# A change to a kernel

A Trainium2 kernel in Tile. Each change is traced through the code before it is run; then its result is given, and at the end why.

## The reference

~~~python
import jax, jax.numpy as jnp
from jax import lax
import numpy as np
D_MODEL = 2048
BATCH = 1
SEQ = 256
DEPTH = 1
GRID_W = 64
GM_GROUPS = 8
GM_HEAD = 128
GM_WIDTH = GM_GROUPS * GM_HEAD
CHUNK = 128
NA_HEADS = 16
NA_HEAD_DIM = 64
NA_WIDTH = NA_HEADS * NA_HEAD_DIM
NA_KR = 8
NA_KC = 16
N_BRANCH = 2
IN_COLS = 2 * GM_WIDTH + 3 * NA_WIDTH + N_BRANCH * D_MODEL
D_FF = 5504
CONV_W = 3
RMS_EPS = 1e-6
LN_EPS = 1e-5
NEG_INF = -1e30
kernel_name = "hybrid_gmlp_natten_convffn_encoder"
def rms_norm(x, g):
    xf = x.astype(jnp.float32)
    y = xf * lax.rsqrt(jnp.mean(xf * xf, axis=-1, keepdims=True) + RMS_EPS)
    return (y * g.astype(jnp.float32)).astype(x.dtype)
def gmlp_branch(uv, ln_g, ln_b, w_s, b_s):
    b, t, _ = uv.shape
    uv = jax.nn.gelu(uv)
    u, v = jnp.split(uv, 2, axis=-1)
    vf = v.astype(jnp.float32)
    mu = jnp.mean(vf, axis=-1, keepdims=True)
    var = jnp.mean(jnp.square(vf - mu), axis=-1, keepdims=True)
    v = ((vf - mu) * lax.rsqrt(var + LN_EPS) * ln_g.astype(jnp.float32)
         + ln_b.astype(jnp.float32)).astype(u.dtype)
    v = v.reshape(b, t // CHUNK, CHUNK, GM_GROUPS, GM_HEAD)
    mixed = jnp.einsum('gpq,bnqgc->bnpgc', w_s, v) + b_s.T[None, None, :, :, None]
    return u * mixed.reshape(b, t, GM_WIDTH)
def neighbourhood_attn(q, k, v, rpb):
    b, t, _ = q.shape
    rows = t // GRID_W
    kr = min(NA_KR, rows)
    def to_grid(z):
        return z.reshape(b, rows, GRID_W, NA_HEADS, NA_HEAD_DIM).transpose(0, 3, 1, 2, 4)
    qg, kg, vg = to_grid(q), to_grid(k), to_grid(v)
    r = jnp.arange(rows)
    row_start = jnp.clip(r - kr // 2, 0, rows - kr)
    row_idx = row_start[:, None] + jnp.arange(kr)[None, :]
    k_blk = kg[:, :, row_idx]
    v_blk = vg[:, :, row_idx]
    c = jnp.arange(GRID_W)
    col_start = jnp.clip(c - NA_KC // 2, 0, GRID_W - NA_KC)
    in_win = (c[None, :] >= col_start[:, None]) & (c[None, :] < col_start[:, None] + NA_KC)
    dr_i = (row_idx - r[:, None]) + (NA_KR - 1)
    dc_i = jnp.clip(c[None, :] - c[:, None], -(NA_KC - 1), NA_KC - 1) + (NA_KC - 1)
    bias = rpb.astype(jnp.float32)[:, dr_i[:, None, :, None], dc_i[None, :, None, :]]
    bias = jnp.where(in_win[None, None, :, None, :], bias, NEG_INF)
    scale = NA_HEAD_DIM ** -0.5
    s = jnp.einsum('bhrcd,bhrikd->bhrcik', qg.astype(jnp.float32),
                   k_blk.astype(jnp.float32)) * scale + bias[None]
    p = jax.nn.softmax(s.reshape(b, NA_HEADS, rows, GRID_W, kr * GRID_W), axis=-1)
    p = p.reshape(b, NA_HEADS, rows, GRID_W, kr, GRID_W)
    o = jnp.einsum('bhrcik,bhrikd->bhrcd', p, v_blk.astype(jnp.float32))
    return o.transpose(0, 2, 3, 1, 4).reshape(b, t, NA_WIDTH).astype(q.dtype)
def mixer_block(x, g_norm, w_in, ln_g, ln_b, w_s, b_s, rpb, w_branch, w_out):
    h = rms_norm(x, g_norm)
    proj = h @ w_in
    uv, qkv, gates = jnp.split(proj, [2 * GM_WIDTH, 2 * GM_WIDTH + 3 * NA_WIDTH], axis=-1)
    q, k, v = jnp.split(qkv, 3, axis=-1)
    y_a = gmlp_branch(uv, ln_g, ln_b, w_s, b_s)
    y_b = neighbourhood_attn(q, k, v, rpb)
    g_a, g_b = jnp.split(jax.nn.sigmoid(gates), 2, axis=-1)
    merged = g_a * (y_a @ w_branch[:GM_WIDTH]) + g_b * (y_b @ w_branch[GM_WIDTH:])
    return x + merged @ w_out
def conv_ffn(x, g_norm, w_up, conv_k, conv_b, w_down):
    h = rms_norm(x, g_norm)
    up = h @ w_up
    t = up.shape[1]
    pad = jnp.pad(up, ((0, 0), (1, 1), (0, 0)))
    up = (pad[:, :t] * conv_k[0] + pad[:, 1:t + 1] * conv_k[1]
          + pad[:, 2:t + 2] * conv_k[2] + conv_b)
    gate, val = jnp.split(up, 2, axis=-1)
    return x + (jax.nn.silu(gate) * val) @ w_down
def setup_inputs(seed: int = 0) -> dict:
    key = jax.random.key(seed)
    ks = jax.random.split(key, 17)
    f32 = jnp.float32
    n = lambda k, s: jax.random.normal(k, s, f32)
    return {
        "x": n(ks[0], (BATCH, SEQ, D_MODEL)),
        "norm_mix": 1.0 + 0.1 * n(ks[1], (DEPTH, D_MODEL)),
        "w_in": n(ks[2], (DEPTH, D_MODEL, IN_COLS)) * D_MODEL ** -0.5,
        "gm_ln_g": 1.0 + 0.1 * n(ks[3], (DEPTH, GM_WIDTH)),
        "gm_ln_b": 0.01 * n(ks[4], (DEPTH, GM_WIDTH)),
        "gm_w_s": n(ks[5], (DEPTH, GM_GROUPS, CHUNK, CHUNK)) * CHUNK ** -0.5,
        "gm_b_s": 1.0 + 0.1 * n(ks[6], (DEPTH, GM_GROUPS, CHUNK)),
        "na_rpb": 0.5 * n(ks[7], (DEPTH, NA_HEADS, 2 * NA_KR - 1, 2 * NA_KC - 1)),
        "w_branch": n(ks[8], (DEPTH, GM_WIDTH + NA_WIDTH, D_MODEL)) * GM_WIDTH ** -0.5,
        "w_out": n(ks[9], (DEPTH, D_MODEL, D_MODEL)) * D_MODEL ** -0.5,
        "norm_ffn": 1.0 + 0.1 * n(ks[10], (DEPTH, D_MODEL)),
        "w_up": n(ks[11], (DEPTH, D_MODEL, 2 * D_FF)) * D_MODEL ** -0.5,
        "conv_k": n(ks[12], (DEPTH, CONV_W, 2 * D_FF)) * CONV_W ** -0.5,
        "conv_b": 0.01 * n(ks[13], (DEPTH, 2 * D_FF)),
        "w_down": n(ks[14], (DEPTH, D_FF, D_MODEL)) * D_FF ** -0.5,
        "norm_final": 1.0 + 0.1 * n(ks[15], (D_MODEL,)),
    }
def reference(x, norm_mix, w_in, gm_ln_g, gm_ln_b, gm_w_s, gm_b_s, na_rpb, w_branch, w_out,
              norm_ffn, w_up, conv_k, conv_b, w_down, norm_final):
    for l in range(DEPTH):
        x = mixer_block(x, norm_mix[l], w_in[l], gm_ln_g[l], gm_ln_b[l], gm_w_s[l], gm_b_s[l],
                        na_rpb[l], w_branch[l], w_out[l])
        x = conv_ffn(x, norm_ffn[l], w_up[l], conv_k[l], conv_b[l], w_down[l])
    return rms_norm(x, norm_final)
_drawn_inputs = setup_inputs
def setup_inputs(seed=0):
    import zlib
    import numpy as np
    out = dict(_drawn_inputs(seed))
    spreads = {}
    factors = {'gm_ln_b': 8.0, 'conv_b': 8.0}
    for name, (base, spread) in spreads.items():
        noise = np.random.default_rng([zlib.crc32(name.encode()), seed]).standard_normal(out[name].shape)
        drawn = base * np.exp(spread * noise) if base else spread * noise
        out[name] = __import__('jax').numpy.asarray(drawn.astype(out[name].dtype))
    for name, factor in factors.items():
        out[name] = (out[name] * factor).astype(out[name].dtype)
    return out
~~~

## The kernel

This version passes the check below. Parts that the changes do not touch are left out, as marked.

~~~python
from contextlib import ExitStack
import concourse.bass as bass
import concourse.tile as tile
from concourse import mybir
from concourse._compat import with_exitstack
from concourse.masks import make_identity
F32 = mybir.dt.float32
BF16 = mybir.dt.bfloat16
F32R = mybir.dt.float32r
AF = mybir.ActivationFunctionType
OP = mybir.AluOpType
AX = mybir.AxisListType
PSUM = bass.MemoryType.PSUM
T = 256
D = 2048
NT = T // 128
KD = D // 128
GMW = 1024
GMG = 8
HEADS = 16
NAW = 1024
DFF = 5504
NF = DFF // 128
IN_COLS = 2 * GMW + 3 * NAW + 2 * D
U0, V0, Q0, K0, VA0, GA0, GB0 = 0, 1024, 2048, 3072, 4096, 5120, 7168
RPB_R, RPB_C = 15, 31
NEG = -1e30
ROWS = T // 64
NBLK = 4
WIN = 32
WIN0 = (0, 8, 24, 32)
HPG = 4
RUN = (ROWS - 1) * RPB_C + WIN
RMS_EPS = 1e-6
LN_EPS = 1e-5
LOAD_AHEAD = 5
SPLIT_AHEAD = 3
WAKE = 9
V_QUADS, V_ORDER = ((5,), (0, 1, 6, 7, 8, 9, 10, 11, 12, 13, 2, 3, 4, 5, 14, 15))
VA_QUADS, VA_ORDER = ((2, 4, 6), (6, 7, 0, 1, 2, 3, 10, 11, 4, 5, 14, 15, 12, 13, 8, 9))
X_TURN = ((0, 0), (3, 1), (4, 2), (5, 3), (1, 4), (2, 5), (6, 6), (7, 9))
SPLIT_TO = (2, 4, 4, 7, 8, 8, 11, 12, 12)
STATS_AT, NORM_AT, LN_AT, LATE_AT, ATTN_AT = ((7, 8, 10, 11, 13, 14, 15, 16), 17, 31, 33, 2)
LOAD_ROWS, LOAD_WS, LOAD_LN, LOAD_LATE = ((8, 11, 14, 17), 30, (24, 26, 28), 20)
GELU_AT = (21, 18)
X_SUMS = ((1, 5, 6), (2, 12, 13), (6, 18, 19))
GATE_KEPT, GATE_MADE = (1, 2, 6), (0, 3, 4)
GATE_QUADS = ((0, 1, 2, 4, 5, 6),) * 2
GATE_ORDER = ((2, 3, 0, 1, 4, 5, 10, 11, 12, 13, 6, 7, 8, 9, 14, 15), (8, 9, 6, 7, 12, 13, 14, 15, 2, 3, 0, 1, 4, 5, 10, 11))
GATE_SPLIT = ({0: (2, 4, 3), 3: (1, 2, 1)}, {3: (2, 2, 2), 0: (4, 2, 1)})
GATE_TILES = (0, 1, 2, 0, 1, 2, 2, 1, 0)
GATE_FIRST = (40, (44, 46, 48, 48), (49, 51))
GATE_JOB = (3, (6, 6, 7, 7), (9, 12))
GATE_SUMS = ((0, 38, 40, "y4", "y5"), (3, 39, 40, "y6", "y7"))
GATE_LATE, Y_LATE, TURN_LATE = 7, 44, 2
KEEP_AT = (22, 25, 29)
OUT_PAIRS = (0, 1, 2, 3, 4)
OUT_SUMS = (1, 3, 6, 9, 13)
OUT_QUADS = ((1, 2, 3, 4, 5),) * 2
OUT_ORDER = ((10, 11, 0, 1, 6, 7, 2, 3, 8, 9, 4, 5, 12, 13, 14, 15),) * 2
OUT_SET = 3
OUT_JOB = (10, (15, 15, 15, 15), (17, 20))
OUT_SPLIT = ({3: (16, 14), 4: (5, 5)}, {3: (12, 10), 4: (12, 10)})
TURN_X2 = (13, 1)
# ... lines 65 to 77 stand in the diff
@with_exitstack
def trunk_kernel(ctx, tc, x, x_t, vecs, w_in, ln_g, ln_b, w_st, b_s, rpb, w_branch, w_out, w_up, w_down,
                 norm_final, out):
    nc = tc.nc
    ctx.enter_context(tc.manual_schedule())
    def pool(name, side="left", bufs=1, space=None):
        kw = {} if space is None else {"space": space}
        st = ExitStack()
        p = st.enter_context(tc.tile_pool(name=name, bufs=bufs, side=side, reuse_waits="tile", **kw))
        return p, st
    def keep(name, side="left", bufs=1, space=None):
        p, st = pool(name, side, bufs, space)
        ctx.push(st)
        return p
    psum = keep("psum", bufs=8, space=PSUM)
    const = keep("const")
    wpool = keep("weights")
    tmp = keep("tmp")
    hpool = keep("hT")
    turns, turns_st = pool("turns")
    turns = {"p": turns}
    ypool, y_st = pool("yT", "right")
    junk = tmp.tile([128, 512], F32, name="junk")
    def bank():
        return psum.tile([128, 512], F32, name="bank")
    pieces = []
    def plan(src, row0, nk, blocks):
        first = len(pieces)
        for k in range(0, nk, 2):
            pieces.append((src, row0 + k * 128, min(2, nk - k), blocks, 128 * src.shape[-1]))
        return first
    def plan_wide(src, row0, order, c0):
        first = len(pieces)
        for k in order:
            pieces.append((src, row0 + k * 128, 2, (c0, 512, 1, 0), 512))
        return first
    raw, split_t = {}, {}
    whole, units, halved = {}, {}, set()
    n_loaded = [0]
    n_split = [0]
    def load_to(n):
        while n_loaded[0] < min(n, len(pieces)):
            i = n_loaded[0]
            n_loaded[0] += 1
            if i in preload:
                for f in preload[i]:
                    f()
            src, r0, kn, (c0, cn, nb, cs), step = pieces[i]
            if i in halved:
                kn = 1
            w = wpool.tile([128, 2, 512], F32, name="wraw", bufs=LOAD_AHEAD)
            ld = src.shape[-1]
            if i == 0:
                for k in range(kn):
                    nc.sync.dma_start(w[:, k, :cn], src[r0:r0 + 128, c0 + k * step:c0 + k * step + cn])
            elif nb == 1:
                nc.sync.dma_start(
                    w[:, :kn, :cn],
                    bass.AP(tensor=src.tensor, offset=src.offset + r0 * ld + c0,
                            ap=[[ld, 128], [step, kn], [1, cn]]))
            else:
                for b in range(nb):
                    nc.sync.dma_start(
                        w[:, :kn, b * cn:(b + 1) * cn],
                        bass.AP(tensor=src.tensor, offset=src.offset + r0 * ld + c0 + b * cs,
                                ap=[[ld, 128], [step, kn], [1, cn]]))
            raw[i] = w
            if i in whole:
                whole[i] = w
    def split_to(n):
        while n_split[0] < min(n, len(pieces)):
            i = n_split[0]
            n_split[0] += 1
            src, r0, kn, (c0, cn, nb, cs), step = pieces[i]
            w = raw.pop(i)
            if i == len(pieces) - 1:
                h, l = (ff["twice"].tile([128, 2, 512], F32R, name=n) for n in ("h13", "l13"))
            else:
                h = wpool.tile([128, 2, 512], F32R, name="whi", bufs=SPLIT_AHEAD + 1)
                l = wpool.tile([128, 2, 512], F32R, name="wlo", bufs=SPLIT_AHEAD + 1)
# ... lines 158 to 175 left out
    def at(i, f):
        tasks.setdefault(i, []).append(f)
# ... lines 178 to 230 left out
    def run_group(g, by_block=0):
# ... lines 232 to 235 left out
        for i in range(n0, n1 - by_block):
            begin(i)
            h, l = split_t.pop(i)
            if ps is None:
# ... lines 240 to 280 left out
    def sum_acts_at(i, j, box, pair, room, name, early=False):
# ... lines 282 to 316 left out
    def weight_sums(i, box, room, halves=False):
# ... lines 318 to 340 left out
    def run_wide(g, tail=0):
# ... lines 342 to 357 left out
        for i in range(n0, n1 - tail):
            begin(i)
            q, r = divmod(i - n0, 2)
            if C is None and q in quads:
                c = [bank() for _ in range(8)]
                P, C = [c[0], c[3], c[5], c[4]], [c[1:3], c[6:]]
            elif C is None:
# ... lines 365 to 373 left out
            if r == 0:
                if P is None:
# ... lines 376 to 461 left out
    def split_pair(p, dsts, gs):
        for kk in range(2):
            nc.scalar.activation(dsts[kk][:, 0, :], p[:, kk * T:(kk + 1) * T], AF.Copy,
                                 scale=1.0 if gs is None else gs[:, kk:kk + 1])
        for kk in range(2):
            hi, lo, v = dsts[kk][:, 0, :].bitcast(F32), dsts[kk][:, 1, :], p[:, kk * T:(kk + 1) * T]
            if gs is None:
# ... lines 469 to 496 left out
    def open_y():
# ... lines 498 to 505 left out
        at(Y_LATE, rest)
# ... lines 507 to 536 left out
    def ln_stats():
# ... lines 538 to 544 left out
        box = {}
        def squares(t):
            for c in range(2):
                nc.scalar.activation(junk, gm_pool["v"][t][:, c * 512:(c + 1) * 512], AF.Square,
                                     bias=nm[:, t:t + 1], accum_out=s4[:, t, c:c + 1])
# ... lines 550 to 553 left out
        def normal(t):
            v = gm_pool["v"][t]
            nc.scalar.activation(v, v, AF.Identity, scale=box["r"][:, t:t + 1], bias=nr[:, t:t + 1])
# ... lines 557 to 606 left out
    at_pool = {}
    def ev_va_sums(P, i):
        def go():
            va = at_pool["va"] = [first_room(n, F32) for n in ("t13", "t24")]
            at_pool["va4"] = [[v[:, c] for c in range(2)] for v in va]
            post_sums(P, at_pool["va4"], junk)
        at(i + 1, go)
    def ev_va(ps, i):
        add_sums(ps, at_pool["va4"])
        va = at_pool["va"]
# ... lines 617 to 619 left out
        def windows(r):
            for b in range(NBLK):
                c0 = (r % 2) * 64 + WIN0[b]
                nc.gpsimd.dma_start(at_pool["v"][r * WIN:(r + 1) * WIN, b, :],
# ... lines 624 to 632 left out
    def ev_qk(j):
        def done(ps, i):
# ... lines 635 to 638 left out
            def spread():
                rb = st1["rb"]
                q = at_pool["p"].tile([128, 2, T], F32, name="qp")
# ... lines 642 to 645 left out
                at_pool["qk", j] = (q, a)
# ... lines 647 to 649 left out
    def bias_start(i, g):
        A = at_pool["p"]
        runs = []
        def load(b, r):
# ... lines 654 to 661 left out
        def keep_window(b):
            t, half = divmod(b, 2)
            own = slice(half * 64, (half + 1) * 64)
            bias = at_pool["bias", g][own, t]
# ... lines 666 to 670 left out
            def select(dst, src, n, side):
                sign, base, k0, k1 = side
                nc.gpsimd.affine_select(out=dst[:, :, k0:k1], in_=src[:, :, k0:k1] if src is dst else src,
                                        pattern=[[0, n], [4 * sign, k1 - k0]], compare_op=OP.is_ge, fill=NEG,
                                        base=base + 4 * sign * k0, channel_multiplier=sign)
            for h in range(HPG):
                run = runs[t][own, h]
                select(bias[:, 2 * (h % 2) + h // 2].rearrange("p (i k) -> p i k", k=WIN),
                       bass.AP(tensor=run.tensor, offset=run.offset, ap=[run.ap[0], [RPB_C, ROWS], [1, WIN]]),
                       ROWS, sides[0])
            m = bias.rearrange("p h (i k) -> p (h i) k", k=WIN)
            select(m, m, HPG * ROWS, sides[1])
        def mask(t):
            if t == 0:
                at_pool["bias", g] = A.tile([128, NT, HPG, 128], F32, name="bias")
            for b in (2 * t, 2 * t + 1):
                keep_window(b)
        for n in range(NBLK * ROWS):
            at(i + n // 4, lambda n=n: load(*divmod(n, ROWS)))
        for t in range(NT):
            at(i + 6 + t, lambda t=t: mask(t))
    def attend(j, i):
        A = at_pool["p"]
        box = {}
        last = HEADS // 4 - 1
        def scores():
            q, a = at_pool.pop(("qk", j))
# ... lines 698 to 708 left out
            sc = A.tile([128, 2, NT, 256], F32, name="sc")
            bias = at_pool["bias", j].rearrange("p t (s m) n -> p s t (m n)", s=2)
            for s in range(2):
                nc.vector.scalar_tensor_tensor(sc[:, s], pp[s].rearrange("p (t n) -> p t n", t=NT), 0.125,
                                               bias[:, s], op0=OP.mult, op1=OP.add)
            mx = const.tile([128, 8], F32, name="mx", bufs=2)
            sm = const.tile([128, 8], F32, name="sm", bufs=2)
            w = sc.rearrange("p s t (m n) -> p (s t m) n", m=2)
# ... lines 717 to 720 left out
        def soft(ns):
            w, mx, sm = box["p"], box["mx"], box["sm"]
            for n in ns:
                nc.scalar.activation(w[:, n], w[:, n], AF.Exp, bias=mx[:, n:n + 1], accum_out=sm[:, n:n + 1])
# ... lines 725 to 738 left out
        def apply():
            pT = box["pT"]
            pp = bank()
            for m in range(2):
                for b in range(NBLK):
                    for s in range(2):
                        h, q = 4 * j + 2 * m + s, (b % 2) * 64
                        nc.tensor.matmul(pp[s * 64:(s + 1) * 64, m * T + b * 64:m * T + (b + 1) * 64],
                                         at_pool["v"][:, b, h * 64:(h + 1) * 64],
                                         pT[:, 4 * s + 2 * (b // 2) + m, q:q + 64],
                                         start=True, stop=True, skip_group_check=True)
            at_pool["done"] = at_pool.get("done", 0) + 2
# ... lines 751 to 754 left out
        def point():
            if j > 1:
                at_pool["apply", j - 2]()
            if j:
                at_pool["turn", j - 1]()
            scores()
        def behind():
            at_pool["apply", j - 1]()
            turn()
        at_pool["turn", j], at_pool["apply", j] = turn, apply
# ... lines 765 to 801 left out
    def ev_branch(br, j):
        def done(ps, i):
# ... lines 804 to 806 left out
            if br == 1:
# ... lines 808 to 813 left out
                at(i + 1 if j == 3 else g_m2[0][1] + TURN_LATE if j == 1 else i + 2, lambda: turn_m(j))
# ... lines 815 to 905 left out
    def ev_up(f0, nb):
        def done(ps, i):
# ... lines 908 to 916 left out
            def conv(b):
                c = []
                for u, ch in ((a[b], f0 + b), (a[n + b], NF + f0 + b)):
                    nc.vector.tensor_mul(u, u, rs["rb"])
                    v = ff["p"].tile([128, T], F32, name="tc", bufs=4)
                    nc.scalar.activation(v, u, AF.Identity, scale=ck[:, 1, ch:ch + 1], bias=ck[:, 3, ch:ch + 1])
# ... lines 923 to 929 left out
            def gate(b, g, v):
# ... lines 931 to 934 left out
                if b and (f0 // 2 in ff["kept"] or f0 // 2 in DOWN_LATE):
# ... lines 936 to 940 left out
            def sums_split():
                w = own["w"]
                if f0 // 2 in DOWN_LATE:
# ... lines 944 to 964 left out
    def square_columns(t, j, v=None):
        nc.scalar.activation(junk, columns_of(t, j) if v is None else v, AF.Square, accum_out=fin["ss"][:, t, j:j + 1])
# ... lines 967 to 969 left out
    def ev_down(ps, i):
# ... lines 971 to 976 left out
        def columns(j):
            for t in range(NT):
                at(i + SCALE_AT[2 * j + t], lambda t=t: scale_columns(t, j))
            at(i + SCALE_AT[2 * j + 1] + 3, fin["load"])
# ... lines 981 to 987 left out
    def finish(ps, t, c):
# ... lines 989 to 1012 left out
        nc.scalar.activation(q, ss, AF.Sqrt, scale=1.0 / D, bias=pt)
# ... lines 1014 to 1020 left out
        def scale(c0, c1, u=None):
            w = v[:, c0:c1]
            nc.vector.tensor_scalar(w, w if u is None else u, both, None, op0=OP.mult)
# ... lines 1024 to 1043 left out
    w_br, w_o, w_u, w_d = w_branch[0], w_out[0], w_up[0], w_down[0]
# ... lines 1045 to 1073 left out
    g_kept, x_kept = {}, {}
# ... lines 1075 to 1084 left out
    def kept_sums(pair, box):
# ... lines 1086 to 1091 left out
        o = sums_room(f"s{n}", F32R)
        nc.sync.dma_start(o.bitcast(F32), x_kept[pair])
        box["s"] = sums_of(o)
        gate_held[n] = pair, box["s"]
    g_gw = [wide(w_in2, 0, GATE_ORDER[br], (GA0, GB0)[br] + 1024, xt, GATE_QUADS[br], sums_room,
                 (ev_gate_sums(br), ev_gate_wide(br)), stored=kept_sums, lead=(2, 4)[br], behind=((), (0,))[br],
                 split=(GATE_SPLIT[br], split_read(g_kept, br, lambda pair, name: sums_room("k" + name, F32R), nc.sync)))
            for br in range(2)]
    g_m2 = [g_branch(br, j) for j in (2, 3) for br in range(2)]
    out_room = {n: f"h{m}" for m, n in enumerate(("s0", "s1", "s2", "s3", "h13", "l13", "h24", "l24"))}
    def out_sums_room(name, dt):
        if name in ("s0", "s1", "s2", "s3"):
            return hpool.tile([128, 2, 512], dt, name=out_room[name])
        return sums_room("l24" if name == "f" else name, dt)
    def split_ahead(src, kept, room, high, queue, pair, g, c0, load_at, adds, splits, later, raw=None, last=False):
        box = {}
        def load():
            w = box["w"] = (at_pool[raw] if raw else room()).tile([128, 4, 512], F32, name="tw")
            ld = src.shape[-1]
            queue.dma_start(w, bass.AP(tensor=src.tensor, offset=src.offset + pair * 256 * ld + c0,
                                           ap=[[ld, 128], [128 * ld, 2], [1, 1024]]))
        def add(d, a, b):
            w = box["w"]
            nc.vector.tensor_add(w[:, d], w[:, a], w[:, b])
        def split(c):
            w = box["w"][:, c:c + 2]
            h = box[c] = room().tile([128, 2, 512], F32R, name=high(c))
            nc.scalar.activation(h, w, AF.Copy)
            nc.vector.tensor_sub(w.bitcast(F32R), w, h.bitcast(F32))
        def write(c, n):
            for dst, v in zip(kept[pair, g][n], (box[c].bitcast(F32), box["w"][:, c:c + 2])):
                queue.dma_start(dst, v)
        at(load_at, load)
        for i, (d, a, b) in zip(adds, ((0, 0, 1), (1, 1, 3), (3, 0, 3), (2, 2, 3))):
            if last:
                at(i - 1, lambda i=i, d=d, a=a, b=b: at(i, lambda: add(d, a, b)))
            else:
                at(i, lambda d=d, a=a, b=b: add(d, a, b))
        for i, c, name in zip(splits, (0, 2), ("13", "24")):
            at(i, lambda c=c: split(c))
            at(i + later, lambda c=c, name=name: write(c, name))
    def split_rows(name, pair, g):
        return {m: [dram.tile([128, 2, 512], F32, name=f"{name}_{h}{m}_{pair}_{g}") for h in "hl"]
                for m in ("13", "24")}
    def out_split_tile(pair, name):
        if pair == OUT_SET:
            return hpool.tile([128, 2, 512], F32R, name=out_room[name])
        return rs["twice"].tile([128, 2, 512], F32R, name=name)
    t_kept = {}
    g_o = [wide(w_o, 0, OUT_ORDER[g], g * 1024, lambda k: mg["mT"][k], OUT_QUADS[g], sums_room,
                (ev_sums(2 * g, sums_room), ev_out(g)), m_sums, split=(OUT_SPLIT[g], split_read(t_kept, g, out_split_tile)), late=g == 0) for g in range(2)]
    dram = keep("dram", space=bass.MemoryType.DRAM)
    for n, (pair, g) in enumerate((pair, g) for g in range(2) for pair in OUT_SPLIT[g]):
        t_kept[pair, g] = split_rows("out", pair, g)
        i = g_at[2 * n][1]
        split_ahead(w_o, t_kept, lambda: at_pool["jobs"], lambda c: f"th{c}", nc.sync, pair, g, g * 1024, i + OUT_JOB[0], [i + a for a in OUT_JOB[1]],
                    [i + a for a in OUT_JOB[2]], 4, last=True)
    for n, (pair, br) in enumerate((pair, br) for br in range(2) for pair in GATE_SPLIT[br]):
        g_kept[pair, br] = split_rows("gate", pair, br)
        i, (a, b, c) = (g_at[2 * n][1], GATE_JOB) if n else (0, GATE_FIRST)
        split_ahead(w_in2, g_kept, lambda: at_pool["jobs"],
                    lambda c: f"th{c}", nc.sync, pair, br, (GA0, GB0)[br] + 1024, i + a, [i + k for k in b],
                    [i + k for k in c], 3, "jobs2" if n else "jobs")
    def keep_sums(q):
        nc.gpsimd.dma_start(x_kept[q], first_sums[2 * q]["tile"].bitcast(F32))
    for n, q in enumerate(GATE_KEPT):
        at(KEEP_AT[n], lambda q=q: keep_sums(q))
    for q in GATE_KEPT + GATE_MADE:
        x_kept[q] = dram.tile([128, 2, 512], F32, name=f"xsums{q}")
    def sums_job(q, i, j, tiles):
        box = {}
        def sums():
            w, box["o"] = tiles()
            box["w"], a = w, x_pairs[q]
            f = w[:, 0].rearrange("p (k t) -> p k t", k=2)
            nc.vector.tensor_add(f, a[:, :, 0, :].bitcast(F32), a[:, :, 1, :].bitcast(F32))
            act_blocks(w[:, 1], *(f[:, k, t * 128:(t + 1) * 128] for k in range(2) for t in range(2)))
        def split():
            w, o = box["w"], box["o"]
            nc.scalar.activation(o[:, 0], w[:, 1], AF.Copy)
            nc.vector.tensor_sub(o[:, 1], w[:, 1], o[:, 0].bitcast(F32))
        at(i, sums)
        at(j, split)
        at(j + 2, lambda: nc.gpsimd.dma_start(x_kept[q], box["o"].bitcast(F32)))
    def in_y(names):
        return [ypool.tile([128, 2, 512], dt, name=n) for n, dt in zip(names, (F32, F32R))]
    def in_jobs():
        t = at_pool["jobs2"].tile([128, 4, 512], F32, name="tw")
        return t[:, :2], t[:, 2:].bitcast(F32R)
    for q, i, j, w, o in GATE_SUMS:
        sums_job(q, i, j, lambda w=w, o=o: in_y((w, o)))
    sums_job(GATE_MADE[-1], g_at[8][1] + GATE_LATE, g_at[8][1] + GATE_LATE + 1, in_jobs)
    for n, q in enumerate(OUT_PAIRS):
        i = g_m2[0][1] + OUT_SUMS[n]
        at(i, lambda n=n, q=q: turned_sums(q, m_sums[2 * q]))
        at(i + 1, lambda n=n, q=q: act_sums_split(m_sums[2 * q], out_sums_room, f"s{n}"))
    g_up = []
    for f in range(0, NF, 2):
        nb = min(2, NF - f)
        g_up.append(stationary(w_u, 0, KD, f * 128, nb * 128, 2, DFF, lambda k: rs["h", k], ev_up(f, nb)))
    h_room = {n: f"h{i}" for i, n in enumerate(("t13", "t24", "h13", "h24", "l13", "l24", "s0", "s1"))}
    def down_room(name, dt):
        return hpool.tile([128, 2, 512], dt, name=h_room[name])
    def freed(pair):
        return ff["ap"][pair].rearrange("p a b t -> p a (b t)")
    def stored(pair, box):
        if pair in DOWN_LATE:
            o = freed(DOWN_LATE[pair][0])
            nc.gpsimd.dma_start(o.bitcast(F32), ff["late"][pair])
            box["s"] = sums_of(o)
            return
        first = "turn" not in ff
        n = ff["turn"] = -1 if first else (ff["turn"] + 1) % 3
        if first:
            o = three(down_room("l24", F32R))
        elif n == 2:
            o = ff["third"].tile([128, 2, 384], F32R, name="s2")
        else:
            o = three(down_room(f"s{n}", F32R))
        nc.gpsimd.dma_start(o.bitcast(F32), ff["kept"][pair])
        box["s"] = [(o[:, 0, n * 128:(n + 1) * 128], o[:, 1, n * 128:(n + 1) * 128]) for n in range(3)]
        box["s"].append((fourth(pair, 0), fourth(pair, 1)))
    def down_split_tile(pair, name):
        if pair in DOWN_LATE:
            return freed(DOWN_LATE[pair][1 + ("h13", "l13", "h24", "l24").index(name)])
        return ff["twice"].tile([128, 2, 512], F32R, name=name)
    d_kept = {}
    def down_order(g):
        kept = list(DOWN_ORDER if g else DOWN_PAIRS)
        free = [p for p in range(NF // 2) if p not in kept]
        pairs = [(kept if q in DOWN_QUADS[g] else free).pop(0) for q in range(NF // 2)]
        return tuple(2 * p + kk for p in pairs for kk in range(2)) + (NF - 1,)
    g_dn = [wide(w_d, 0, down_order(g), g * 1024, lambda k: ff["a"][k], DOWN_QUADS[g], down_room,
                 (ev_sums(2 * g, down_room), ev_down if g == 0 else finish), stored=stored,
                 ahead={p: n[0] for p, n in DOWN_LEADS[g].items()},
                 split=({p: DOWN_LEADS[g].get(p, (6, 6)) for p in (*DOWN_SPLIT, *(DOWN_LATE if g else ()))}, split_read(d_kept, g, down_split_tile))) for g in range(2)]
    ff["late"] = {p: dram.tile([128, 2, 512], F32, name=f"sums{p}") for p in DOWN_LATE}
    ff["kept"] = {p: dram.tile([128, 2, 384], F32, name=f"sums{p}") for p in DOWN_PAIRS}
    for p, turn in zip(DOWN_SPLIT, DOWN_JOBS):
        for g in range(2):
            d_kept[p, g] = split_rows("down", p, g)
# ... lines 1233 to 1239 stand in the diff
    first_chunk = X_TURN[1][0]
    preload[2] = [lambda: load_xt(2 * first_chunk, 1)]
    preload[3] = [lambda: load_xt(2 * first_chunk + 1, 1)]
    for n, (c, _) in enumerate(X_TURN[2:]):
        preload.setdefault(n + 4, []).append(lambda c=c: load_xt(2 * c, 2))
    for n, i in enumerate(LOAD_ROWS):
        preload.setdefault(i, []).append(lambda n=n: load_x(512 * n, 512))
    at(0, lambda: x_split(0))
    at(0, lambda: split_to(1))
    at(1, lambda: x_split(2 * first_chunk))
    at(1, lambda: split_to(3))
    at(1, lambda: x_split(2 * first_chunk + 1))
    for c, i in X_TURN[2:]:
        at(i, lambda c=c: x_chunk(c))
    def x_stats(c, t):
        nc.scalar.activation(junk, xs[:, t, c * 512:(c + 1) * 512], AF.Square, accum_out=xsq[:, t, c:c + 1])
    for n, i in enumerate(STATS_AT):
        at(i, lambda n=n: x_stats(*divmod(n, 2)))
    at(NORM_AT, x_norm)
    at(LATE_AT, lambda: st1.__setitem__("rb", bcast_cols(st1["r"])))
    G, G_st = pool("gmlp", "right")
    gm_pool["p"] = G
    gm_pool["wsT"] = G.tile([128, GMG, 128], F32, name="wsT")
    gm_pool["g"] = G.tile([128, GMW], F32, name="lng")
    gm_pool["b"] = G.tile([128, GMW], F32, name="lnb")
    gm_pool["bs"] = G.tile([128, GMG, 128], F32, name="bsb")
    preload[LOAD_WS] = [load_ws]
    for n, (dst, src) in enumerate(((gm_pool["g"], ln_g), (gm_pool["b"], ln_b),
                                    (gm_pool["bs"].rearrange("p a b -> p (a b)"), b_s))):
        preload[LOAD_LN[n]] = [lambda dst=dst, src=src: nc.sync.dma_start(
            dst, bass.AP(tensor=src.tensor, offset=src.offset, ap=[[0, 128], [1, GMW]]))]
    preload.setdefault(LOAD_LATE, []).append(load_late)
    def open_attn():
        xin_st.close()
        A, at_pool["st"] = pool("attn")
        at_pool["p"] = A
        at_pool["v"] = A.tile([128, NBLK, NAW], F32, name="vw")
        bias_start(g_u[1][1] + 2, 0)
        at_pool["jobs"], at_pool["jobs_st"] = pool("jobs")
    at(g_u[0][1] + ATTN_AT, open_attn)
    run_wide(g_v)
    run_wide(g_va)
    for g in g_u:
        run_group(g)
    run_group(g_at[0])
    G_st.close()
    at_pool["jobs2"], jobs2_st = pool("jobs2")
    mg["p"], mg_st = pool("merge", "right")
    mg["fp"], f_st = pool("turned", "right")
    for g in g_at[1:]:
        run_group(g)
    run_group(g_m[0])
    assert at_pool["done"] == HEADS // 2
    jobs2_st.close()
    at_pool["jobs_st"].close()
    at_pool["st"].close()
    turns_st.close()
    open_m(0)
    s_room["p"], s_st = pool("sums")
    for g in g_m[1:]:
        run_group(g)
    for g in g_gw:
        run_wide(g)
    s_st.close()
    open_m(1)
    s_room["p"], s_room["st"] = pool("sums")
    for g in g_m2:
        run_group(g)
    rs["ss"] = const.tile([128, NT, 4], F32, name="ss_2")
    def open_x2():
        f_st.close()
        mg_st.close()
        y_st.close()
        xp, xp_st = pool("x2", "right")
        ctx.push(xp_st)
        rs["x2"] = xp.tile([128, NT, D], F32, name="x2")
        rs["twice"], rs["twice_st"] = pool("twice")
        for j in range(4):
            at(g_o[0][1] + (2 if j < 2 else 9), lambda j=j: load_residual(j))
    at(g_o[0][1] + 2, open_x2)
    for g in g_o:
        run_wide(g)
# ... lines 1322 to 1358 left out
    fin["load"] = load_fin
# ... lines 1360 to 1395 left out
~~~

## The check

Each version is built for the chip and then run in the instruction-level simulator with its race detector on. The run must end, and the outputs must be finite and agree with the reference within bounds. A version can fail by a data race, a semaphore race, a deadlock, NaN or inf, wrong values, a read of memory that it has not written, or a refusal by the build. The simulator fills memory that was never written with NaN and refuses most reads of bytes that still belong to an earlier tile. Tile gives a tile its slot at its first write; tiles of one tag take their slots in the order in which the code first writes them, while other ready work may be reordered; a deadlock over slots is found when the kernel is built.

## Change 1, to the kernel above

~~~diff
--- before.py
+++ after.py
@@ -65,13 +65,13 @@
 Y_GAP = 224
 PAD = 16
 DOWN_PAIRS = (2, 3, 5, 6, 7, 9, 10, 11, 13, 14, 15, 16, 17, 18)
-DOWN_QUADS = ((1, 3, 5, 6, 7, 9, 10, 11, 13, 14, 15, 17, 18, 19), (1, 2, 4, 5, 6, 8, 9, 10, 12, 13, 14, 15, 16, 17, 18))
-DOWN_ORDER = (2, 3, 5, 6, 7, 9, 10, 11, 13, 14, 15, 12, 16, 17, 18)
-DOWN_LATE = {12: (0, 2, 3, 1, 5)}
+DOWN_QUADS = ((1, 3, 5, 6, 7, 9, 10, 11, 13, 14, 15, 17, 18, 19), (1, 2, 4, 5, 6, 8, 9, 10, 11, 12, 13, 14, 15, 16, 17, 18))
+DOWN_ORDER = (2, 3, 5, 6, 7, 9, 10, 11, 8, 13, 14, 15, 12, 16, 17, 18)
+DOWN_LATE = {8: (0, 2, 3, 1, 5), 12: (6, 7, 4, 9, 10)}
 LATE_JOBS = ((12, 0, (8, 10, 10, 11, 11, 12, 13), 0),)
 DOWN_SPLIT = (2, 6, 10, 14, 17)
 DOWN_JOBS = ((0, 2), (4, 6), (8, 10), (12, 14), (16, 18))
-DOWN_LEADS = ({2: (4, 16, 16), 3: (5,), 5: (8,), 6: (7, 8, 8)}, {12: (6, 14, 10)})
+DOWN_LEADS = ({2: (4, 16, 16), 3: (5,), 5: (8,), 6: (7, 8, 8)}, {8: (6, 14, 6), 12: (6, 14, 6)})
 TWICE_AT = -15
 SCALE_AT = (14, 15, 22, 23)
 FIN_AT = 36
@@ -1233,7 +1233,7 @@
             i = g_up[turn[g]][1]
             split_ahead(w_d, d_kept, lambda: ff["more"], lambda c: "so", nc.gpsimd, p, g, g * 1024, i, range(i + 6, i + 10), (i + 10, i + 12), 0)
     for p, group, (load, *rest), later in LATE_JOBS:
-        d_kept[p, 1] = split_rows("down", p, 1)
+        d_kept[p, 1] = split_rows("down", p, 1); d_kept[8, 1] = split_rows("down", 8, 1)
         i = g_at[group][1]
         split_ahead(w_d, d_kept, lambda: at_pool["jobs"], lambda c: f"th{c}", nc.gpsimd, p, 1, 1024, i + load,
                     [i + k for k in rest[:4]], [i + k for k in rest[4:]], later, raw="jobs2")
~~~

### Trace

1. Hunks, in the diff's order:
 - `DOWN_QUADS[1]` gains position 11. `DOWN_ORDER` gains pair 8 before 13.
 - `DOWN_LATE` gains key 8 with freed activation tiles 0, 2, 3, 1, 5. Key 12 moves to 6, 7, 4, 9, 10.
 - `DOWN_LEADS[1]` gains 8: (6, 14, 6), and 12 goes from (6, 14, 10) to (6, 14, 6).
 - In the `LATE_JOBS` loop, `d_kept[8, 1] = split_rows("down", 8, 1)` makes four more DRAM tiles.

2. Order of group 1. `DOWN_QUADS[1]` holds 1,2,4,5,6,8 to 18, which is 16 positions, and `DOWN_ORDER` has 16 entries. `NF` is 43, so `range(NF // 2)` is 21 pairs. The free pairs are 0, 1, 4, 19, 20 and the free positions are 0, 3, 7, 19, 20. The result is 0, 2, 3, 1, 5, 6, 7, 4, 9, 10, 11, 8, 13, 14, 15, 12, 16, 17, 18, 19, 20. Both `pop(0)` lists come out exactly empty, so the counts agree.

3. Group 0. `DOWN_PAIRS` and `DOWN_QUADS[0]` have 14 entries each, unchanged. Pair 8 stays a free pair there. The split set for g=0 uses `DOWN_LATE if g else ()`, so group 0 does not take kept rows for pair 8. This closes at that expression.

4. Are the freed tiles dead when pair 8 reuses them? Pair 8 is at position 11, pieces 22 and 23 of the group if each k counts one. Tiles 0, 2, 3, 1, 5 are at positions 0 to 4, last used at steps 8 and 9. By the name index, h13 and l13 take tiles 2 and 3, dead after step 5; a lead of 14 gives step 8. h24 and l24 take 1 and 5, dead after step 9; a lead of 6 gives step 16. The sums take tile 0. These are consistent with that reading of the leads, whose code in `wide` is left out.

5. The same for pair 12, at position 15, step 30. h13 and l13 take 7 and 4, positions 6 and 7, dead after step 15; the lead gives 16. h24 and l24 take 9 and 10, dead after step 19; the lead gives 24. The sums take tile 6, dead after step 11. No overlap between the two sets of five is present either. No fault shows here.

6. Who writes the stored sums of pair 8? `ff["late"]` is built `for p in DOWN_LATE`, so it now has a tile for 8. `stored(8, box)` reads `ff["late"][8]`. The writer sits in `sums_split`, under `if f0 // 2 in DOWN_LATE:`, which f0 = 16 now enters; its body is left out. The condition is by membership, so it generalises as far as the printed line shows.

7. Who writes the split weights of pair 8? The split dictionary of g=1 runs over `(*DOWN_SPLIT, *(DOWN_LATE if g else ()))`, that is 2, 6, 10, 14, 17, 8, 12. `split_read(d_kept, g, down_split_tile)` therefore serves pair 8 from `d_kept[8, 1]`, through `down_split_tile(8, ...)`, which returns the freed tiles.
 The only printed writer of such rows is `write` in `split_ahead`: `for dst, v in zip(kept[pair, g][n], ...): queue.dma_start(dst, v)`.

8. Calls of `split_ahead` for the down weights. The `DOWN_SPLIT` loop makes calls for pairs 2, 6, 10, 14, 17 in both groups. The `LATE_JOBS` loop has one entry, `((12, 0, (8, 10, 10, 11, 11, 12, 13), 0),)`, so it runs once with p = 12 and writes the four tiles of `d_kept[12, 1]`. The output and gate calls use `t_kept` and `g_kept`. No call has pair 8.

9. Could `d_kept[8, 1]` alias pair 12's rows? `split_rows` calls `dram.tile` with the name `down_h13_8_1` and so on, different names from `down_h13_12_1`, so the tiles are separate and unwritten. Could lines left out write them? The diff adds only the allocation, and the omitted lines belong to the passing version, where `d_kept` had no key (8, 1). The whole change to the writers is visible and it contains none.

10. DRAM and SBUF space: the new rows are HBM tiles and the reused SBUF tiles already exist, so no on-chip space grows.

11. Weighing. The loads of h13, l13, h24 and l24 for pair 8 in the second down group read four DRAM tiles with no writer on any schedule. The kernel is expected to fail on this read of never-written memory; NaN in the output would only be its consequence. Reuse of freed tiles looks orderly and ranks far below.

Verdict before the run: it reads memory that it has not written, or goes out of bounds (chance of passing: 2 in 100).

### Result

The version produced NaN or inf.

~~~text
NonfiniteError: down_h13_8_1_218 has 131072 nan elements, 100%
~~~

## Trying a fix

Steps 7 to 9 found this fault. `down_h13_8_1_218`, 131072 elements and 100% NaN, is the first of the four rows in `d_kept[8, 1]`, never written. The repair has to supply a `split_ahead` job for pair 8, hence a second `LATE_JOBS` entry.

~~~diff
--- before.py
+++ after.py
@@ -69,5 +69,5 @@
 DOWN_ORDER = (2, 3, 5, 6, 7, 9, 10, 11, 8, 13, 14, 15, 12, 16, 17, 18)
 DOWN_LATE = {8: (0, 2, 3, 1, 5), 12: (6, 7, 4, 9, 10)}
-LATE_JOBS = ((12, 0, (8, 10, 10, 11, 11, 12, 13), 0),)
+LATE_JOBS = ((12, 0, (8, 10, 10, 11, 11, 12, 13), 0), (8, 0, (13, 15, 15, 15, 15, 16, 17), 0))
 DOWN_SPLIT = (2, 6, 10, 14, 17)
 DOWN_JOBS = ((0, 2), (4, 6), (8, 10), (12, 14), (16, 18))
@@ -1234,5 +1234,5 @@
             split_ahead(w_d, d_kept, lambda: ff["more"], lambda c: "so", nc.gpsimd, p, g, g * 1024, i, range(i + 6, i + 10), (i + 10, i + 12), 0)
     for p, group, (load, *rest), later in LATE_JOBS:
-        d_kept[p, 1] = split_rows("down", p, 1); d_kept[8, 1] = split_rows("down", 8, 1)
+        d_kept[p, 1] = split_rows("down", p, 1)
         i = g_at[group][1]
         split_ahead(w_d, d_kept, lambda: at_pool["jobs"], lambda c: f"th{c}", nc.gpsimd, p, 1, 1024, i + load,
~~~

The loop now makes rows for both pairs and fills them. The new job takes `tw` of `jobs2` at offset 13, after pair 12's last write, and ends at 17, before the gate load at 19 if groups likely span eight pieces. It uses `th0` at 16 and `th2` at 17, before the output job takes them at 17 and 20. The risks are a left-out user of those slots, which would deadlock, and wrong values from the reused activation tiles. Chance of passing: 82 in 100.

The patched version passed the check.

The pass confirms that the second `LATE_JOBS` entry cures the fault. The change's order, leads and freed tiles all stay, and nothing printed is given up. The new job uses `tw`, `th0` and `th2` in the gap after pair 12's job, and the build found no slot deadlock. The forecast guessed at left-out lines for the eight pieces per group, and the pass does not prove that count. The patched version was not run on a chip.

## Why change 1 failed

The check's statement gives the rule: the simulator fills memory that was never written with NaN. The call to `dram.tile` in `split_rows` only allocates and stores nothing. Rows of this kind are filled by `write` inside `split_ahead`. Before the change the only key of `DOWN_LATE` was 12, the one pair that `LATE_JOBS` filled, so each pair that reached `split_read` had its writer.
A chip would be harmed: the matmuls would take whatever bytes lay in HBM as weights (not run).

The trace in hindsight. The real cause was reached. Step 8 decided it, by listing the `split_ahead` calls, and step 9 closed the alias and left-out-writer doubts. The check reported the read as NaN in the unwritten tile, which is the failure on the read itself that step 11 expected. Steps 4 and 5 rest on a reading of the leads in left-out code, and step 6 on the unseen body of `sums_split`. The message settles neither. The patched version keeps those `DOWN_LATE` and `DOWN_LEADS` values, so its pass supports them in the simulator only.

To carry over. When a change adds a key to a table that selects prefilled DRAM rows, list the calls that write rows for that key, because an allocation under the right name writes nothing.
